# A change to a kernel

A Trainium2 kernel in raw Bass. Each change is traced through the code before it is run; then its result is given, and at the end why.

## The inputs

From the reference program:

~~~python
D_MODEL = 1024
BATCH = 1
SEQ = 512
DEPTH = 1
CTX_LEN = 256
GRID_W = 64
A_HEADS = 4
A_DK = 128
A_DV = 128
A_KW = A_HEADS * A_DK
A_VW = A_HEADS * A_DV
A_CHUNK = 64
B_WIDTH = 512
HYENA_ORDER = 2
HYENA_SHORT = 3
HYENA_EMB = 33
HYENA_BANDS = (HYENA_EMB - 1) // 2
HYENA_FFN = 64
HYENA_FAST_DECAY = 0.3
HYENA_SLOW_DECAY = 1.5
HYENA_TARGET = 1e-2
HYENA_SHIFT = 0.05
HYENA_L1_EPS = 1e-6
D_FF = 2816
N_MOD = 9
RMS_EPS = 1e-6
COL_V = 0
COL_FFW = COL_V + A_VW
COL_FBW = COL_FFW + A_KW
COL_Q = COL_FBW + A_KW
COL_G = COL_Q + A_KW
COL_HY = COL_G + A_VW
COL_MERGE = COL_HY + 3 * B_WIDTH
IN_COLS = COL_MERGE + 2 * D_MODEL
DEPTH_2 = 2
D_MIX = D_MODEL
HEAD_DIM = 64
CONV_CH = D_MIX // 4
CONV_K = 3
ATT_HEADS = D_MIX // 2 // HEAD_DIM
ATT_KV_HEADS = 2
ATT_GROUP = ATT_HEADS // ATT_KV_HEADS
WINDOW = 128
BLOCK = 128
GLA_HEADS = D_MIX // 4 // HEAD_DIM
GLA_DK = HEAD_DIM
GLA_DV = HEAD_DIM
GLA_RANK = 16
GLA_NORMALIZER = 16.0
GLA_CHUNK = 32
N_MOD_2 = 6
ROPE_BASE = 10000.0
def setup_inputs(seed=0):
    out = dict(first_inputs(seed))
    for name, value in second_inputs(seed + 1).items():
        if name != "x":
            out[name + "_2"] = value
    return out
def setup_inputs(seed=0):
    import zlib
    import numpy as np
    out = dict(_drawn_inputs(seed))
    spreads = {}
    factors = {'ctx': 8.0,
     'c_ctx': 8.0,
     'mod_b': 2.809,
     'hgrn_lb_logits': 8.0,
     'hyena_conv_b': 6.863,
     'hyena_freq1': 5.181,
     'hyena_freq2': 7.065,
     'b_mod_2': 2.707,
     'norm1_g_2': 3.669,
     'norm2_g_2': 18.112,
     'attn_sink_2': 64.0,
     'gla_gate_b_2': 5.022,
     'gla_norm_g_2': 37.866,
     'final_norm_g_2': 21.373}
    for name, (base, spread) in spreads.items():
        noise = np.random.default_rng([zlib.crc32(name.encode()), seed]).standard_normal(out[name].shape)
        drawn = base * np.exp(spread * noise) if base else spread * noise
        out[name] = __import__('jax').numpy.asarray(drawn.astype(out[name].dtype))
    for name, factor in factors.items():
        out[name] = (out[name] * factor).astype(out[name].dtype)
    return out
~~~

## The kernel

This version passes the check below. Parts that the changes do not touch are left out, as marked.

~~~python
import itertools
from contextlib import ExitStack
from contextlib import contextmanager
import numpy as np
import concourse.bass as bass
from concourse import mybir
ALU = mybir.AluOpType
ACT = mybir.ActivationFunctionType
AX = mybir.AxisListType
F32 = mybir.dt.float32
F32R = mybir.dt.float32r
U8 = mybir.dt.uint8
I32 = mybir.dt.int32
P = 128
D = 1024
# ... lines 16 to 28 left out
RING = 4
RAW = 2
# ... lines 31 to 45 left out
class Tally:
# ... lines 47 to 49 left out
    def now(self, name, more=0, share=1):
        base = self.n.get(name, 0) // share + more
        per = self.per.get(name, 0) // share
        return self.i * per + base if self.i is not None and per else base
    def passed(self, name, count=1):
        self.n[name] = self.n.get(name, 0) + count
    def next(self, name, count=1):
        self.passed(name, count)
        return self.now(name)
    @contextmanager
    def turns(self, i, turns, **per):
        before = dict(self.n)
        self.i, self.per = i, per
        yield
        for name in set(self.n) | set(per):
            grew = self.n.get(name, 0) - before.get(name, 0)
# ... lines 66 to 76 left out
    def read(self, kind, back=1, more=2):
        base = (self.n.get(kind, 0) - back) // 2 + more
        per = self.per.get(kind, 0) // 2
        return self.i * per + base if self.i is not None and per else base
def memory_map():
    at = {}
# ... lines 83 to 85 left out
        at[name] = top
        top += (words + 7) // 8 * 8
    for name, words in (
# ... lines 89 to 91 left out
        ("raw", RING * D), ("wr_hi", RING * D), ("wr_lo", RING * D),
# ... lines 93 to 97 left out
def build(nc, ins, out):
# ... lines 99 to 101 left out
    with ExitStack() as ctx:
        def at(name, shape, words, dt=F32, parts=P):
# ... lines 104 to 128 left out
        raw = fixed("raw", [RING, D])
        wr_hi = fixed("wr_hi", [RING, D], F32R)
        wr_lo = fixed("wr_lo", [RING, D], F32R)
# ... lines 132 to 150 left out
        fa = at("fa0", [2, 2, 512], A["xx_hi"] + 2048), at("fa1", [2, 2, 512], A["raw"])
        early_mods = (raw[:, RAW, :], raw[:, RAW + 1, :], at("early2", [D], A["wr_hi"]), at("early3", [D], A["wr_hi"] + D),
# ... lines 153 to 165 left out
        ed = (arena("ed0", [2, 2, 512], 9088), at("ed1", [2, 2, 512], A["wr_hi"] + 2 * D))
# ... lines 167 to 169 left out
        fabs = at("fabs", [2, 2, 512], A["wr_lo"])
        fsum = at("fsum", [4, 512], A["wr_lo"] + 2 * D)
# ... lines 172 to 181 left out
        def unit_space(tag, w, toks, nsub):
# ... lines 183 to 189 left out
            ex = (arena(f"{tag}_ex0", [toks], w), arena(f"{tag}_ex1", [toks], w + toks),
                  at(f"{tag}_ex2", [toks], A["raw"] + RAW * D))
# ... lines 192 to 207 left out
        def gate_at(i):
            g, i = i // 4, i % 4
            return hyp[:, 3 * g + i, :] if i < 3 else raw[:, RAW + g // 2, g % 2 * NX:(g % 2 + 1) * NX]
# ... lines 211 to 217 left out
        gP = (arena("gP0", [2 * NT], 10 * NT), at("gP1", [2 * NT], A["raw"] + RAW * D))
# ... lines 219 to 258 left out
        assert n_tiles % RING == 0 and RING % RAW == 0
# ... lines 260 to 264 left out
        tile_hi = semaphore("tile_hi")
        tile_lo = semaphore("tile_lo")
# ... lines 267 to 291 left out
        hid_ready = semaphore("hid_ready")
# ... lines 293 to 323 left out
        y_ready = semaphore("y_ready")
# ... lines 325 to 352 left out
        landed = [semaphore(f"landed{s}") for s in range(RAW)]
# ... lines 354 to 359 left out
        query_ready, other_ready, level_ready = semaphore("query_ready"), semaphore("other_ready"), semaphore("level_ready")
        k_stored = [semaphore(f"k_stored{s}") for s in range(5)]
        def tile_slot(tally):
            return tally.n.get("tile_used", 0) % RING
        def pe_tile(pe, tally, groups, order=None, half_done=None):
            s = tile_slot(tally)
            pe.wait_ge(tile_lo, tally.now("tile_used", 1))
            last = None
            for gi, blocks in enumerate(groups):
                slot = tally.take("group")
                pe.wait_ge(slot_free[slot], tally.free("group", 1))
                for bi, (j, spans) in enumerate(blocks):
                    if order is not None and gi == 0:
                        pe.wait_ge(order[0], order[1] + bi + 1)
                    w_hi, w_lo = wr_hi[:, s, j * P:(j + 1) * P], wr_lo[:, s, j * P:(j + 1) * P]
# ... lines 375 to 379 left out
                if half_done is not None and gi == 0:
# ... lines 381 to 383 left out
        def pe_pair(pe, tally, steps, spans, order):
# ... lines 385 to 389 left out
            for k, t in itertools.product(range(steps), range(2)):
                if k == 0:
                    pe.wait_ge(tile_lo, tally.now("tile_used", t + 1))
# ... lines 393 to 395 left out
                w = (s + t) % RING
                w_hi, w_lo = wr_hi[:, w, k * P:(k + 1) * P], wr_lo[:, w, k * P:(k + 1) * P]
# ... lines 398 to 406 left out
        def pe_x_step(pe, tally, k, with_ctx):
            s = tile_slot(tally)
            if k == 0:
                pe.wait_ge(tile_lo, tally.now("tile_used", 1))
                pe.wait_ge(slot_free[tally.place("group")], tally.free("group"))
            slot = tally.place("group")
            w_hi, w_lo = wr_hi[:, s, k * P:(k + 1) * P], wr_lo[:, s, k * P:(k + 1) * P]
# ... lines 414 to 444 left out
        def pe_x_tiles(pe, tally, count, with_ctx, order=None, spans=x_spans):
            for n in range(count):
                pe_tile(pe, tally, [[(k, spans(k, with_ctx)) for k in range(KC)]], order if n == 0 else None)
        def split_tile(act, tally):
            ahead = tally.n["tile_used"] - 1 + RING
            if tally.i is None and ahead >= n_tiles:
                return
            s = ahead % RING
            want = 16 * (ahead // RAW + 1)
            if tally.i is not None:
                want = tally.i * (16 * tally.per["tile_used"] // RAW) + want
            act.wait_ge(tile_used, tally.now("tile_used"))
            act.wait_ge(landed[s % RAW], want)
            act.activation(wr_hi[:, s, :], raw[:, s % RAW, :], ACT.Copy).then_inc(tile_hi, 1)
            act.wait_ge(tile_hi, tally.next("tile_hi"))
        def dve_low_tile(dve, tally):
            ahead = tally.n["tile_used"] - 1 + RING
            if tally.i is None and ahead >= n_tiles:
                return
            s = tally.n.get("tile_hi", 0) % RING
            dve.wait_ge(tile_hi, tally.next("tile_hi"))
            dve.tensor_tensor(wr_lo[:, s, :], raw[:, s % RAW, :], wr_hi[:, s, :], ALU.subtract).then_inc(tile_lo, 1)
        def act_proj(act, tally, dst, n, func=ACT.Copy, done=None):
# ... lines 468 to 480 left out
        def skip_tiles(tally, tiles, groups=None):
            tally.passed("tile_used", tiles)
            tally.passed("group", tiles if groups is None else groups)
# ... lines 484 to 490 left out
        def dve_mod_tile(dve, tally, j, vectors, product):
            place = tally.place("mod_used")
            want = 16 * (tally.n.get("mod_used", 0) // 2 + 1 - NFREQ)
            if tally.i is not None:
                want = tally.i * (16 * tally.per["mod_used"] // 2) + want
            dve.wait_ge(mod_landed[place], want)
            dve_mod_products(dve, tally, raw[:, RAW + place, :], cb, modacc[:, j, :], vectors, product)
# ... lines 498 to 525 left out
        def pe_spread(pe, tally, first, n, groups=1):
# ... lines 527 to 537 left out
        def pe_square_sums(pe, tally, squares, n, step=(ssq_step, "ssq_step"), ready=(sq_ready, "sq_ready")):
# ... lines 539 to 608 left out
        def act_norm(act, tally, with_ctx, shift=0, final=False, both=False, ffn=False):
# ... lines 610 to 654 left out
        def pe_norm(pe, tally, with_ctx, squares):
            parted = with_ctx and squares is tile_squares
# ... lines 657 to 673 left out
        def dve_norm(dve, tally, with_ctx, shift=0, scale=0, gain=None, final=None, both=False, before=None, ffn=False):
            n = NT if with_ctx else NX
            if final is None:
# ... lines 677 to 679 left out
                if gain is not None:
# ... lines 681 to 686 left out
            if before is not None:
                before()
            if both or final is not None:
                tally.take("misc_done")
                dve.wait_ge(root_ready, tally.next("root_ready"))
            if final is None and not both:
# ... lines 693 to 695 left out
            def low(m):
# ... lines 697 to 699 left out
                ins = dve.scalar_tensor_tensor(out=dst, in0=in_two(xt[:, m % 2, 0:NX]),
                                               scalar=mods[:, 8 * shift + m, 0:1], in1=high,
                                               op0=ALU.add, op1=ALU.subtract)
                if with_ctx:
                    ins = dve.scalar_tensor_tensor(out=dst_ctx, in0=in_two(xt[:, m % 2, NX:NT]),
                                                   scalar=mods[:, 8 * shift + m, 1:2], in1=high_ctx,
                                                   op0=ALU.add, op1=ALU.subtract)
                ins.then_inc(x_ready, 1)
                dve.wait_ge(x_ready, tally.next("x_ready"))
            for m in range(KC):
                if final is not None:
# ... lines 711 to 730 left out
            if final is None:
# ... lines 732 to 743 left out
        def pe_ffn(pe, tally, with_ctx):
            x_before = tally.n.get("x_ready", 0)
            tally.passed("x_ready", KC)
            for third, F in enumerate(F_THIRDS):
# ... lines 748 to 751 left out
                with pe.Fori(0, turns) as i, tally.turns(i, turns, tile_used=4, group=4):
                    pe_x_tiles(pe, tally, 4, with_ctx, spans=xa_spans)
                before = tally.n.get("hid_ready", 0)
                tally.passed("hid_ready", F)
                with pe.Fori(0, 2) as i, tally.turns(i, 2, tile_used=4, group=4):
                    for q in range(4):
                        pe_tile(pe, tally, [[(k, hid_spans(k, with_ctx)) for k in range(F)]],
                                (hid_ready, before) if q == 0 else None)
        def act_ffn(act, tally, with_ctx, both=False):
            n = NT if with_ctx else NX
            for third, F in enumerate(F_THIRDS):
                with act.Fori(0, F // 2) as i, tally.turns(i, F // 2, tile_used=4, group=4, tile_hi=4, hhi_ready=2):
# ... lines 764 to 794 left out
                else:
                    with act.Fori(0, 2) as i, tally.turns(i, 2, tile_used=4, group=4, tile_hi=4):
# ... lines 797 to 799 left out
        def dve_ffn(dve, tally, with_ctx, gate, factor, plan=None, both=False):
            n = NT if with_ctx else NX
            bias, m0, loops, which = plan or (0, 0, (0,) * 6, 0)
            if plan is not None:
                dve.wait_ge(cb_ready, which + 1)
            for third, F in enumerate(F_THIRDS):
                vectors = loops[2 * third]
                with dve.Fori(0, F // 2) as i, tally.turns(i, F // 2, tile_used=4, group=4, hhi_ready=2, hid_ready=2, tile_hi=4,
                                                           mod_used=4 if vectors else 0, dve_step=4 * vectors - 3 if vectors else 0):
                    for q in range(2):
# ... lines 810 to 823 left out
                        dve.tensor_tensor(hid[1][:, bass.ds(i * 2 + q, 1), 0:n], ff_raw[:, q:q + 1, 0:n],
                                          hid[0][:, bass.ds(i * 2 + q, 1), 0:n], ALU.subtract).then_inc(hid_ready, 1)
# ... lines 826 to 858 left out
                else:
                    with dve.Fori(0, 2) as i, tally.turns(i, 2, tile_used=4, group=4, mod_used=4 if vectors else 0,
                                                          tile_hi=4, dve_step=4 * vectors - 3 if vectors else 0):
# ... lines 862 to 866 left out
        def dve_residual(dve, tally, slot, m, with_ctx, before=H, wide=False, last=False):
            for v, (a, b) in enumerate(((0, NX), (NX, NT))[:2 if with_ctx else 1]):
# ... lines 869 to 876 left out
                else:
                    ins = dve.scalar_tensor_tensor(out=H[:, bass.ds(m, 1), a:b], in0=gslot(slot)[:, a:b].unsqueeze(1),
                                                   scalar=hgv[:, bass.ds(m, 1), v], in1=before[:, bass.ds(m, 1), a:b],
# ... lines 880 to 1107 left out
        def dve_cum(dve, tally, U):
            bw = U["bw"]
            cum, lf = U["cum"][:, :], U["lf"][:, :]
            if not bw:
# ... lines 1112 to 1114 left out
                dve.tensor_tensor(chunks(U["ek"][:, :]), last, chunks(cum), ALU.subtract).then_inc(decay_in, 1)
                dve.wait_ge(decay_in, tally.next("decay_in"))
            else:
# ... lines 1118 to 1120 left out
                dve.tensor_tensor(U["ek"][:, :], fwd, lf, ALU.subtract).then_inc(dve_step, 1)
                dve.wait_ge(dve_step, tally.next("dve_step"))
                total = chunks(fwd)[:, :, CH - 1:CH].broadcast_to([P, ALLCH, CH])
                dve.tensor_tensor(chunks(cum), total, chunks(U["ek"][:, :]), ALU.subtract).then_inc(decay_in, 1)
                dve.wait_ge(decay_in, tally.next("decay_in"))
        def dve_seam(dve, tally, U, li, toks):
# ... lines 1127 to 1132 left out
            dve.tensor_tensor(x, cum, a, ALU.subtract).then_inc(ex_in, 1)
# ... lines 1134 to 1142 left out
        def dve_unit(dve, tally, U, q, k, nsub, toks, oacc, ahead, head, clear=False):
# ... lines 1144 to 1178 left out
            elif clear:
# ... lines 1180 to 1197 left out
                    ins = dve.scalar_tensor_tensor(out=dst, in0=U["S"][:, n_, :], scalar=U["dec"][:, c:c + 1], in1=src,
                                                   op0=ALU.mult, op1=ALU.add)
# ... lines 1200 to 1213 left out
            if head is not None:
                head()
            put(nl - 1)
            if head is not None:
# ... lines 1218 to 1282 left out
        def act_head_norm(act, tally, count, n, width, squares, oacc, gates, out_pair, first, before, between):
# ... lines 1284 to 1287 left out
            before()
# ... lines 1289 to 1295 left out
        def dve_head_norm(dve, tally, count, n, oacc, gates, w, out_pair, first, gates_ready):
# ... lines 1297 to 1302 left out
            def low(h):
                dve.wait_ge(ohi_ready, tally.next("ohi_ready"))
                dve.tensor_tensor(out_pair[1][:, first + h, 0:n], gates[:, h, 0:n], out_pair[0][:, first + h, 0:n],
                                  ALU.subtract).then_inc(mix_ready, 1)
# ... lines 1307 to 1390 left out
        def act_filters(act, tally):
# ... lines 1392 to 1412 left out
            def split(s):
                act.wait_ge(landed[s % RAW], 16 * (s // RAW + 1))
                act.activation(wr_hi[:, s, :], raw[:, s % RAW, :], ACT.Copy).then_inc(tile_hi, 1)
                act.wait_ge(tile_hi, tally.next("tile_hi"))
# ... lines 1417 to 1483 left out
        def pool_filters(pool):
            pool.memset(ssq_first[:, :], 0.0).then_inc(ssq_step, 1)
            def pairs(q):
# ... lines 1487 to 1495 left out
                for i, op in enumerate((ALU.add, ALU.subtract)):
                    nc.gpsimd.tensor_tensor(dst[:, i, :, :], rows[:, :, 0, :], rows[:, :, 1, :], op
                                            ).then_inc(pairs_ready, 1)
            def fold(q):
                o, pair = q // 2, q % 2
                pool.wait_ge(pairs_ready, 2 * q + 2)
                for i, op in enumerate((ALU.add, ALU.subtract)):
# ... lines 1503 to 1526 left out
            pool.wait_ge(tile_lo, 2)
            for s in (2, 3):
                pool.wait_ge(tile_hi, s + 1)
                nc.gpsimd.tensor_tensor(wr_lo[:, s, :], raw[:, s % RAW, :], wr_hi[:, s, :],
                                        ALU.subtract).then_inc(tile_lo, 1)
        def dve_filters(dve, tally):
# ... lines 1533 to 1535 left out
            def argument(layer):
# ... lines 1537 to 1546 left out
                dve.tensor_scalar(fk[:, :], fk[:, :], MAGIC, None, ALU.subtract).then_inc(dve_step, 1)
# ... lines 1548 to 1595 left out
            def low(s):
                dve.wait_ge(tile_hi, s + 1)
                dve.tensor_tensor(wr_lo[:, s, :], raw[:, s % RAW, :], wr_hi[:, s, :], ALU.subtract).then_inc(tile_lo, 1)
# ... lines 1599 to 1626 left out
        def pe_values(pe, tally, count, vt, order=None):
# ... lines 1628 to 1706 left out
        def act_hgrn(act, tally):
# ... lines 1708 to 1720 left out
            for u in range(8):
                def hy_tile(i):
                    act_proj(act, tally, hyp[:, i, :], NX)
                def ahead(li, nxt=u + 1, u=u, hy0=at_hy):
# ... lines 1725 to 1728 left out
                    elif li == 6 and HY_TILES[u] == 3:
# ... lines 1730 to 1732 left out
                    elif nxt < 8 and li == 3:
                        split_tile(act, tally)
                    elif nxt < 8 and li == 5:
                        act_log_forget(act, tally, nxt)
                    elif nxt < 8 and li == 6:
# ... lines 1738 to 1759 left out
        def dve_hgrn(dve, tally):
# ... lines 1761 to 1764 left out
            dve.tensor_tensor(lb[:, 0, :], a, lb[:, 2, :], ALU.subtract).then_inc(dve_step, 1)
            dve.wait_ge(dve_step, tally.next("dve_step"))
            dve.tensor_tensor(lb[:, 1, :], b, lb[:, 2, :], ALU.subtract).then_inc(lb_in, 1)
# ... lines 1768 to 1790 left out
            for u in range(8):
                def ahead(li, nxt=u + 1):
# ... lines 1793 to 1800 left out
                    elif nxt < 8 and li == 6:
# ... lines 1802 to 1827 left out
            def low(h):
                dve.wait_ge(ohi_ready, tally.next("ohi_ready"))
                dve.tensor_tensor(oab[1][:, h, :], g1s[:, h, :], oab[0][:, h, :], ALU.subtract).then_inc(mix_ready, 1)
# ... lines 1831 to 1920 left out
        def dve_fold(dve, tally, src):
            dve.tensor_tensor(hfold[:, 0, 1:256], src[:, 1:256], src[:, 511:256:-1], ALU.add).then_inc(hv_ready, 1)
            dve.tensor_tensor(hfold[:, 1, 1:256], src[:, 1:256], src[:, 511:256:-1], ALU.subtract
# ... lines 1924 to 1926 left out
        def dve_hyena(dve, tally, finish):
            for g in range(4):
                hv = hvs[g % 2]
                skip_tiles(tally, 4)
                for o in range(2):
# ... lines 1932 to 1964 left out
                    dve.tensor_tensor(hY[:, 0:4, :], hY[:, 0:4, :], K[:, 4:8, :], ALU.subtract).then_inc(dve_step, 1)
# ... lines 1966 to 1982 left out
                    dve.tensor_tensor(v[:, 511:256:-1], v[:, 511:256:-1], odd[:, 1:256], ALU.subtract
# ... lines 1984 to 1996 left out
                dve.tensor_tensor(oab[1][:, 4 + g, :], hv[:, 0, :], oab[0][:, 4 + g, :], ALU.subtract
                    ).then_inc(mix_ready, 1)
                dve.wait_ge(mix_ready, tally.next("mix_ready"))
        def pe_merge(pe, tally):
# ... lines 2001 to 2003 left out
            with pe.Fori(0, 2) as i, tally.turns(i, 2, tile_used=4, group=8):
# ... lines 2005 to 2007 left out
            before = tally.n.get("y_ready", 0)
            tally.passed("y_ready", KC)
            with pe.Fori(0, 2) as i, tally.turns(i, 2, tile_used=4, group=4):
                for q in range(4):
                    pe_tile(pe, tally, [[(k, spans(yy, k)) for k in range(KC)]], (y_ready, before) if q == 0 else None)
# ... lines 2013 to 2025 left out
        def dve_merge(dve, tally):
# ... lines 2027 to 2031 left out
            for m in range(KC):
# ... lines 2033 to 2047 left out
                dve.tensor_tensor(yy[1][:, m, :], a, yy[0][:, m, :], ALU.subtract).then_inc(y_ready, 1)
# ... lines 2049 to 2077 left out
        def pe_gla(pe, tally, toks):
# ... lines 2079 to 2101 left out
            before = None
            for i in range(4):
# ... lines 2104 to 2107 left out
                for pos in range(len(LEVELS)):
                    pe_gated_level(pe, tally, U, pos)
                    pe_between(pe, tally, kinds, pos)
                    if before is not None and pos == 0:
                        turned = pe_gated_turn(pe, tally, before, keys_ready)
                    elif before is not None and pos == 2:
                        pe_gated_states(pe, tally, before, turned)
                    elif before is not None and pos == 4:
                        pe_gated_values(pe, tally, before)
                before, keys_ready = U, tally.next("level_ready", 2)
            turned = pe_gated_turn(pe, tally, before, keys_ready)
            for k in range(KC):
                if k == 4:
                    pe_gated_states(pe, tally, before, turned)
                pe_x_step(pe, tally, k, with_ctx)
            pe_gated_values(pe, tally, before)
# ... lines 2124 to 2158 left out
            act_gated_other(act, tally, gated_unit(0, toks))
            if layer == 0:
                act.wait_ge(final_ready, tally.next("final_ready", KC))
                act.dma_start(h2_kept[:, :, 0:toks], H[:, :, 0:toks]).then_inc(h2_stored, 16)
            for t in range(2):
                act_proj(act, tally, gg[:, t, 0:toks], toks, ACT.Silu)
            act.preload_act_table_set(LOG_EXP)
            tally.passed("misc_done", 2)
            act.wait_ge(h2_stored, 16 * (layer + 1))
            def side_tile(i):
                n = toks if i < 6 else NT
                act_proj(act, tally, hx[:, i, 0:n], n)
            act.wait_ge(s_clear, tally.next("s_clear"))
            for i in range(4):
                U, after = gated_unit(i, toks), gated_unit(i + 1, toks) if i < 3 else None
                gate = (tally.take("misc_done"), tally.read("misc_done")) if i < 3 else None
                for pos in range(len(LEVELS)):
                    ms, done, read = tally.take("misc_done"), tally.now("misc_done"), tally.read("misc_done")
                    if pos == 0 and i:
                        act_gated_turn(act, tally)
                    if pos == 0 and i < 3:
                        soft(i + 1, *gate)
                    if pos == 1 and i:
                        side_tile(2 * i - 1)
                    if pos == 2 and i:
                        act_gated_states(act, tally)
                    if pos == 4 and i:
                        tally.passed("misc_done")
                    if pos == 4 and i < 3:
                        act_gated_factors(act, tally, after)
                        act_gated_other(act, tally, after)
                    if pos == 5:
                        side_tile(2 * i)
                    if pos == 4:
                        last_masked = misc_free[ms], read
                    if pos == 5:
                        act.wait_ge(*last_masked)
                    if len(LEVELS) - 1 - pos in BLOCK_LEVELS:
                        act_put(act, tally, U, len(LEVELS) - 1 - pos, 2, toks, ms, done, read)
            act_gated_turn(act, tally)
            act_gated_states(act, tally)
            tally.passed("misc_done")
            side_tile(7)
            def load_rope():
                act.dma_start(rope[:, :, :], ins["rope"]).then_inc(rope_landed, 16)
                act.preload_act_table_set(LOG_EXP)
                act_proj(act, tally, araw[:, 0, 0:toks], toks)
            def first_queries():
                act_proj(act, tally, araw[:, 1, 0:toks], toks)
            act_head_norm(act, tally, 2, toks, HD, hsq2, oacc2, gg, mo, 6, load_rope, first_queries)
        def dve_gla(dve, tally, layer, toks):
            dve.tensor_copy(small[:, 0:1], vec("final_w")).then_inc(arena_free, 1)
            dve.wait_ge(arena_free, tally.next("arena_free"))
            dve.wait_ge(lrw_hi, tally.next("lrw_hi"))
# ... lines 2213 to 2219 stand in the diff
            dve.wait_ge(misc_free[ms], tally.read("misc_done"))
            dve.wait_ge(gate_landed, 16 * (layer + 1))
            dve.tensor_copy(small[:, 0:1], vec("final_w")).then_inc(lr_ready, 1)
            dve.wait_ge(lr_ready, tally.next("lr_ready"))
            def gate(U):
                ms = tally.take("misc_done")
                dve.wait_ge(misc_done, tally.now("misc_done"))
                dve.tensor_scalar(U["T"][:, 0:NT], mslot(ms)[:, 0:NT], vec("gate_b", 4 * layer + U["u"]), None,
                                  ALU.add).then_inc(misc_free[ms], 1)
                dve.wait_ge(misc_free[ms], tally.read("misc_done"))
            def log_gate(U):
                lf = U["T"][:, 0:NT]
                dve.wait_ge(ge_ready, tally.next("ge_ready"))
                dve.scalar_tensor_tensor(out=lf, in0=lf, scalar=0.0, in1=U["K"][:, :], op0=ALU.min, op1=ALU.subtract
                    ).then_inc(dve_step, 1)
                dve.wait_ge(dve_step, tally.next("dve_step"))
            gate(gated_unit(0, toks))
            log_gate(gated_unit(0, toks))
            dve_gated_tree(dve, tally, gated_unit(0, toks))
            if layer == 0:
                dve_block_end(dve, tally)
            skip_tiles(tally, 4)
            for back in (1, 2):
                dve.wait_ge(slot_free[tally.place("group", back)], tally.read("group", back))
            dve.tensor_copy(blkf[:, :].rearrange("p (h f) -> p h f", h=2),
                            blk[:, :].unsqueeze(2).broadcast_to([P, 2, HD])).then_inc(dve_step, 1)
            dve.wait_ge(dve_step, tally.next("dve_step"))
            for t in range(2):
                dve.tensor_tensor(own[:, t, 0:toks], gq[:, t, 0:toks], gk[:, t, 0:toks], ALU.mult).then_inc(own_ready, 1)
            tally.passed("own_ready", 2)
            dve.memset(gS[:, :, :], 0.0).then_inc(s_clear, 1)
            dve.wait_ge(s_clear, tally.next("s_clear"))
            for i in range(2):
                dve.memset(gated_unit(i, toks)["P"], 0.0).then_inc(p_clear, 1)
            dve.wait_ge(p_clear, tally.next("p_clear", 2))
            dve_gated_queries(dve, tally, gated_unit(0, toks))
            for t in range(2):
                ms = tally.take("misc_done")
                dve.wait_ge(misc_done, tally.now("misc_done"))
                dve.scalar_tensor_tensor(out=oacc2[:, t, 0:toks], in0=mslot(ms)[:, 0:toks], scalar=2.0,
                                         in1=oacc2[:, t, 0:toks], op0=ALU.mult, op1=ALU.mult).then_inc(misc_free[ms], 1)
                dve.wait_ge(misc_free[ms], tally.read("misc_done"))
# ... lines 2262 to 2267 stand in the diff
                if after is not None:
                    gate(after)
                for pos in range(len(LEVELS)):
                    ms, done, read = tally.take("misc_done"), tally.now("misc_done"), tally.read("misc_done")
                    dve.wait_ge(misc_done, done)
                    dve_gated_widen(dve, tally, U, pos)
                    if len(LEVELS) - 1 - pos not in BLOCK_LEVELS:
                        dve_gated_put(dve, tally, U, pos, ms, read)
                    if before is not None and pos == 0:
                        tally.passed("misc_done")
                    elif before is not None and pos == 2:
                        freed = misc_free[tally.take("misc_done")], tally.read("misc_done")
                    elif before is not None and pos == 3:
                        dve_gated_states(dve, tally, before, *freed)
                    if after is not None and pos == 2:
                        log_gate(after)
                    elif after is not None and pos == 3:
                        dve_gated_tree(dve, tally, after)
                    if before is not None and pos == 4:
# ... lines 2287 to 2292 stand in the diff
                        dve_conv2_in(dve, tally, layer, toks, 0)
                    elif after is None and pos == 3:
                        dve_conv2_taps(dve, tally, layer, toks, 0)
                    elif after is None and pos == 4:
                        dve_conv2_out(dve, tally, toks, 0)
                        dve_conv2_in(dve, tally, layer, toks, 1)
                    elif after is None and pos == 5:
                        dve_conv2_taps(dve, tally, layer, toks, 1)
                skip_tiles(tally, 2)
                before = U
            tally.passed("misc_done")
            freed = misc_free[tally.take("misc_done")], tally.read("misc_done")
# ... lines 2305 to 2310 stand in the diff
                act.activation(mo[0][:, t, 0:toks], hx[:, 4 + t, 0:toks], ACT.Copy).then_inc(ohi_ready, 1)
                act.wait_ge(ohi_ready, tally.next("ohi_ready"))
        def dve_conv2_low(dve, tally, toks):
            for t in range(2):
                dve.wait_ge(ohi_ready, tally.next("ohi_ready"))
                dve.tensor_tensor(mo[1][:, t, 0:toks], hx[:, 4 + t, 0:toks], mo[0][:, t, 0:toks], ALU.subtract
                    ).then_inc(mix_ready, 1)
                dve.wait_ge(mix_ready, tally.next("mix_ready"))
        def conv2_parts(toks):
            return ((0, NX, 1), (NX, NT, 3))[:2 if toks == NT else 1]
        def dve_conv2_in(dve, tally, layer, toks, t):
            if t == 0:
                dve.memset(cu[:, :], 0.0).then_inc(dve_step, 1)
                dve.wait_ge(dve_step, tally.next("dve_step"))
            for a, b, sh in conv2_parts(toks):
                dve.tensor_tensor(cu[:, a + sh:b + sh], hx[:, t, a:b], hx[:, 2 + t, a:b], ALU.mult
                    ).then_inc(dve_step, 1)
                dve.wait_ge(dve_step, tally.next("dve_step"))
        def dve_conv2_taps(dve, tally, layer, toks, t):
            for a, b, sh in conv2_parts(toks):
                w = 6 * layer
                dve.tensor_scalar(cy[:, a:b], cu[:, a + sh - 1:b + sh - 1], vec("conv2_w", w + t), None,
                                  ALU.mult).then_inc(dve_step, 1)
                dve.wait_ge(dve_step, tally.next("dve_step"))
                for tap in (1, 2):
                    dve.scalar_tensor_tensor(out=cy[:, a:b], in0=cu[:, a + sh - 1 + tap:b + sh - 1 + tap],
                                             scalar=vec("conv2_w", w + 2 * tap + t), in1=cy[:, a:b],
                                             op0=ALU.mult, op1=ALU.add).then_inc(dve_step, 1)
                    dve.wait_ge(dve_step, tally.next("dve_step"))
        def dve_conv2_out(dve, tally, toks, t):
            dve.tensor_tensor(hx[:, 4 + t, 0:toks], cy[:, 0:toks], hx[:, 4 + t, 0:toks], ALU.mult
                ).then_inc(conv_ready, 1)
            dve.wait_ge(conv_ready, tally.next("conv_ready"))
        def att_items(toks):
            return [(c, s, qb) for c in range(4) for qb in range(toks // P) for s in range(2)]
        def key_parts(qb):
            ctx = [4, 5]
            if qb >= XCH:
                return [(ctx, 512)], 0
            if qb == XCH - 1:
                return [(ctx, 256), ([qb - 1, qb], 512)], 0
            local = [b for b in (qb - 1, qb, qb + 1) if b >= 0]
            return [(local, 512 - len(local) * P), (ctx, 512)], 5 - len(local)
        def key_blocks(qb):
            return [b for blocks, _ in key_parts(qb)[0] for b in blocks]
        def pe_rope(pe, tally, src, back):
            pe.wait_ge(slot_free[tally.place("group", back)], tally.read("group", back))
            place = tally.place("misc_done")
            pe.wait_ge(misc_free[place], tally.free("misc_done"))
            m = mslot(place)
            pe.matmul(m[:, 0:NX], rot[:, :], src[:, 0:NX], start=True, stop=True).then_inc(misc_done, 1)
            tally.passed("misc_done")
        def fifths_to(items, p):
            return sum(len(key_blocks(qb)) > 4 for _, _, qb in items[0:2 * p:2])
# ... lines 2365 to 2367 left out
        def pe_attention(pe, tally, toks):
# ... lines 2369 to 2392 left out
            def scores(p):
# ... lines 2394 to 2402 left out
                for blocks, col in parts:
                    n = len(blocks) * P
                    for s, place in enumerate(places):
# ... lines 2406 to 2408 left out
                        if blocks is parts[-1][0]:
# ... lines 2410 to 2507 left out
        def dve_attention(dve, tally, layer, toks):
# ... lines 2509 to 2589 left out
            def leave(c):
                dve.wait_ge(ohi_ready, tally.next("ohi_ready"))
                dve.tensor_tensor(mo[1][:, 2 + c, 0:toks], ao[:, c % 2, 0:toks], mo[0][:, 2 + c, 0:toks],
                                  ALU.subtract).then_inc(mix_ready, 1)
# ... lines 2594 to 2610 left out
        def pe_out2(pe, tally, with_ctx):
# ... lines 2612 to 2614 left out
            with pe.Fori(0, 2) as i, tally.turns(i, 2, tile_used=4, group=4):
# ... lines 2616 to 2628 left out
        def dve_out2(dve, tally, with_ctx):
# ... lines 2630 to 2634 left out
            dve.wait_ge(tile_lo, tally.n["tile_hi"])
# ... lines 2636 to 2655 left out
        def _(sp):
            for dst, src in first_sp:
                sp.dma_start(dst, src).then_inc(first_landed, 16)
            def load_tile(t):
                sp.dma_start(raw[:, t % RAW, :], ins["stream"][t]).then_inc(landed[t % RAW], 16)
            def load_mod(j):
                sp.dma_start(raw[:, RAW + j % 2, :], ins["mod_stream"][j]).then_inc(mod_landed[j % 2], 16)
            def load_early_mod(j):
                sp.dma_start(early_mod(j), ins["mod_stream"][j]).then_inc(early_landed[j % 4], 16)
            load_early_mod(0)
            for dst, src in second:
                sp.dma_start(dst, src).then_inc(second_landed, 16)
            for j in range(1, 4):
                load_early_mod(j)
            for dst, src in third[3:]:
                sp.dma_start(dst, src).then_inc(third_landed, 16)
            for j in range(4, 2 * NFREQ):
                sp.wait_ge(mod_used, j - 3)
                if j == 10:
                    sp.wait_ge(pairs_ready, 6)
                    sp.wait_ge(abs_ready, 6)
                load_early_mod(j)
                if j == 8:
                    for dst, src in tables:
                        sp.dma_start(dst, src).then_inc(tables_landed, 16)
                if j == 10:
                    sp.wait_ge(pairs_ready, 8)
                    sp.wait_ge(abs_ready, 8)
                    load_tile(0)
                    load_tile(1)
            for t in (2, 3):
                sp.wait_ge(tile_lo, t - 1)
                load_tile(t)
            mod_at, turn = 2 * NFREQ, 1
            for turns, mods_too, free in TURNS:
                if free:
                    sp.wait_ge(cb_free, free)
                with sp.Fori(turn, turn + turns) as i:
                    for s in range(RING):
                        sp.wait_ge(tile_lo, i * RING + (s - 1))
                        sp.dma_start(raw[:, s % RAW, :],
                                     ins["stream"][bass.ds(i * RING + s, 1)].rearrange("a p n -> (a p) n")
                                     ).then_inc(landed[s % RAW], 16)
                        if mods_too:
                            j = i * RING + (mod_at - RING * turn + s)
                            sp.wait_ge(mod_used, j - 1)
                            sp.dma_start(raw[:, RAW + s % 2, :],
                                         ins["mod_stream"][bass.ds(j, 1)].rearrange("a p n -> (a p) n")
                                         ).then_inc(mod_landed[s % 2], 16)
                turn += turns
                mod_at += RING * turns if mods_too else 0
            assert turn * RING == n_tiles and mod_at == ins["mod_stream"].shape[0]
            for m in range(KC):
                sp.wait_ge(final_ready, KC + m + 1)
                sp.dma_start(out[m], H[:, m, 0:NX]).then_inc(out_landed, 16)
            sp.wait_ge(out_landed, 16 * KC)
            for s in range(5):
                sp.wait_ge(k_stored[s], K_STORED[s])
        @block.gpsimd
# ... lines 2715 to 2726 stand in the diff
            pe.wait_ge(first_landed, 16 * len(first))
            for stage in STAGES:
                if stage == "filters":
                    pe_filters(pe, tally)
                elif stage == "block1_ffn1":
                    pe_norm(pe, tally, True, first_squares)
                    pe_ffn(pe, tally, True)
                elif stage == "block1_mix":
                    pe_norm(pe, tally, True, tile_squares)
                    pe_hgrn(pe, tally)
                    pe_hyena(pe, tally)
                    pe_merge(pe, tally)
                elif stage == "block1_ffn2":
                    pe_norm(pe, tally, False, merge_squares)
                    pe_ffn(pe, tally, False)
                elif stage[:-1] == "block2_mix":
                    toks = NT if stage[-1] == "0" else NX
                    if toks == NT:
                        pe_both_norms(pe, tally)
                    else:
                        pe_norm(pe, tally, True, tile_squares)
                    pe_gla(pe, tally, toks)
                    pe_attention(pe, tally, toks)
                    pe_out2(pe, tally, toks == NT)
                elif stage[:-1] == "block2_ffn":
                    with_ctx = stage[-1] == "0"
                    pe_norm(pe, tally, with_ctx, tile_squares)
                    pe_ffn(pe, tally, with_ctx)
                elif stage == "final":
                    pe_norm(pe, tally, False, tile_squares)
        @block.scalar
        def _(act):
            tally = Tally()
            for stage in STAGES:
                if stage == "filters":
                    act_filters(act, tally)
                elif stage == "block1_ffn1":
                    act_norm(act, tally, True, ffn=True)
                    for s in range(5):
                        act.wait_ge(k_stored[s], K_STORED[s])
                    act_ffn(act, tally, True)
                elif stage == "block1_mix":
                    act.dma_start(h_kept, H[:, :, 0:NX]).then_inc(h_stored, 16)
                    act_norm(act, tally, True, 3)
                    act_hgrn(act, tally)
                    act_hyena(act, tally)
                    act_merge(act, tally)
                elif stage == "block1_ffn2":
                    act.dma_start(H[:, :, NX:NT], ins["ctx2"]).then_inc(ctx2_landed, 16)
                    act_norm(act, tally, False, 6)
                    act_mod_input(act, tally, 1)
                    act_ffn(act, tally, False, both=True)
                elif stage[:-1] == "block2_mix":
                    toks = NT if stage[-1] == "0" else NX
# ... lines 2781 to 2788 left out
                elif stage[:-1] == "block2_ffn":
# ... lines 2790 to 2794 left out
                elif stage == "final":
                    act_norm(act, tally, False, final=True)
        @block.vector
        def _(dve):
            tally = Tally()
            dve.memset(small[:, 48:49], EPS).then_inc(dve_step, 1)
            dve.wait_ge(dve_step, tally.next("dve_step"))
            dve.memset(small[:, 49:50], EPS * EPS).then_inc(dve_step, 1)
            dve.wait_ge(dve_step, tally.next("dve_step"))
            dve.memset(mods[:, :, :], 0.0).then_inc(dve_step, 1)
            dve.wait_ge(dve_step, tally.next("dve_step"))
            for j, place in enumerate((*slot_free, *misc_free)):
                dve.memset(small[:, 56 + j:57 + j], 0.0).then_inc(place, 1)
            dve.wait_ge(first_landed, 16 * len(first))
            for stage in STAGES:
                if stage == "filters":
                    dve_filters(dve, tally)
                    dve.wait_ge(third_landed, 16 * len(third))
                    dve.wait_ge(tables_landed, 16 * len(tables))
                    tally.passed("tile_hi", RING)
                    tally.passed("ssq_step", KC)
                    tally.passed("sq_ready", KC)
                elif stage == "block1_ffn1":
                    dve_norm(dve, tally, True, 0, 1, ffn=True)
                    dve.wait_ge(tile_lo, RING)
                    dve_ffn(dve, tally, True, 2, 0.5, (VEC_AT["mod_b"][0], 16, (2, 2, 1, 1, 0, 1), 0))
                elif stage == "block1_mix":
                    dve_norm(dve, tally, True, 3, 4)
                    finish = dve_hgrn(dve, tally)
                    dve_hyena(dve, tally, finish)
                    dve_merge(dve, tally)
                elif stage == "block1_ffn2":
                    dve_norm(dve, tally, False, 6, 7)
                    dve_ffn(dve, tally, False, 8, 0.5, (VEC_AT["b_mod0"][0], 0, (2, 2, 2, 2, 0, 0), 1), both=True)
                elif stage[:-1] == "block2_mix":
                    layer = int(stage[-1])
                    toks = NX if layer else NT
                    if layer == 0:
                        dve.wait_ge(ctx2_landed, 16)
                    dve_norm(dve, tally, True, 0, 1, gain=vec("n1g", 8 * layer, 8), both=layer == 0)
                    dve_gla(dve, tally, layer, toks)
                    dve_conv2_low(dve, tally, toks)
                    dve_attention(dve, tally, layer, toks)
                    dve_out2(dve, tally, toks == NT)
                elif stage[:-1] == "block2_ffn":
                    layer = int(stage[-1])
                    dve_norm(dve, tally, layer == 0, 3, 4, gain=vec("n2g", 8 * layer, 8), ffn=layer == 0)
                    dve_ffn(dve, tally, layer == 0, 5, 1.0,
                            None if layer else (VEC_AT["b_mod1"][0], 0, (2, 1, 1, 1, 0, 0), 2))
                elif stage == "final":
                    dve_norm(dve, tally, False, final=vec("final2", 0, 8))
STAGES = ("filters", "block1_ffn1", "block1_mix", "block1_ffn2", "block2_mix0", "block2_ffn0", "block2_mix1",
          "block2_ffn1", "final")
TURNS = ((12, True, 0), (3, False, 0), (2, True, 0), (16, False, 0), (12, True, 1), (12, False, 0), (12, True, 2),
         (28, False, 0))
HY_TILES = (1, 1, 1, 1, 1, 1, 3, 3)
LOG_EXP = "natural_log_exp_and_others"
DFT_STEPS = ((0, 0), (0, 1), (0, 2), (1, 0), (1, 1), (1, 2), (2, 2), (2, 3), (3, 2), (3, 3),
             (4, 2), (4, 3), (4, 0), (4, 1), (5, 2), (5, 3), (6, 0), (6, 1), (7, 0), (7, 1))
# ... lines 2854 to 2859 stand in the diff
PI_F = 3.14159250
K_STORED = (64, 64, 64, 64, 32)
EVEN_SUM, EVEN_DIFF, ODD_SUM, ODD_DIFF = (0, 0), (1, 0), (0, 1), (1, 1)
FILTER_STEPS = tuple((c, (*kind, pair)) for c, kinds in enumerate((
    (EVEN_SUM,), (EVEN_SUM, EVEN_DIFF), (ODD_DIFF,), (ODD_DIFF,),
    (EVEN_DIFF, EVEN_SUM), (EVEN_DIFF,), (ODD_SUM,), (ODD_SUM,)))
    for kind in kinds for pair in range(1 if c == 1 and kind == EVEN_DIFF else 2))
FILTER_ORDER = ("z1", "z2", "h00", "h02", "h01", "h03", "h10", "h12", "a0", "h11", "h13", "d00", "d01", "d02", "d03",
                "d04", "d05", "d06", "d07", "a1", "d10", "d11", "d12", "d13", "d14", "d15", "d16", "d17")
FILTER_TOKENS = np.concatenate([np.arange(256), [256], np.arange(511, 256, -1)])
ATT_SCALE = HD ** -0.5
def _tiles(w):
    n = w.shape[1] // P
    return w.reshape(KC, P, n, P).transpose(2, 1, 0, 3).reshape(n, P, D)
def _mod_tiles(w):
    return w.T.reshape(-1, P, D)
def _ffn_tiles(gate, up, down):
    out = []
    at = 0
    g, u = _tiles(gate), _tiles(up)
    for F in F_THIRDS:
        d = down[at * P:(at + F) * P].reshape(F, P, KC, P).transpose(2, 1, 0, 3).reshape(KC, P, F * P)
        t = np.concatenate([np.stack([g[at:at + F], u[at:at + F]], 1).reshape(2 * F, P, D),
                            np.pad(d, ((0, 0), (0, 0), (0, D - F * P)))], 0)
        out.append(t)
        at += F
    return out
def _cols(v):
    v = np.asarray(v)
    return v.reshape(-1, P).T
def _tables():
    t = {}
    eye = np.eye(P, dtype=np.float32)
    t["ident"], t["ones"] = eye, np.ones((P, P), np.float32)
    idx = np.arange(P)
    t["blk"] = (idx[:, None] // HD == np.arange(2)[None, :]).astype(np.float32)
    r = np.zeros((P, P), np.float32)
    for m in range(P):
        if m % 32 < 16:
            r[m + 16, m] = -1.0
        else:
            r[m - 16, m] = 1.0
    t["rot"] = r
    t["reset"] = np.broadcast_to((np.arange(NT) % CH != 0).astype(np.float32), (P, NT)).copy()
    mk = np.zeros((P, 2, 8, HD), np.int32)
    s, q = idx[:, None], idx[None, :]
    for li, b in enumerate(LEVELS):
        same = s // (2 * b) == q // (2 * b)
        first_s, first_q = (s // b) % 2 == 0, (q // b) % 2 == 0
        later, earlier = ~first_q[0], first_q[0]
        mk[:, 0, li] = (same & first_s)[:, later]
        mk[:, 1, li] = (same & ~first_s)[:, earlier]
    t["masks"] = mk
# ... lines 2913 to 2942 left out
    S = -np.sin(a)
# ... lines 2944 to 2989 left out
    pos = np.where((h // 32 == 0)[:, None], row[None], col[None])
# ... lines 2991 to 3075 left out
~~~

## The check

Each version is built for the chip and then run in the instruction-level simulator with its race detector on. The run must end, and the outputs must be finite and agree with the reference within bounds. A version can fail by a data race, a semaphore race, a deadlock, NaN or inf, wrong values, a read of memory that it has not written, or a refusal by the build. The simulator fills memory that was never written with NaN and refuses most reads of bytes that still belong to an earlier tile. The race detector takes semaphore waits and drains, with what follows from them, as order. Queue order serves between TensorE's matmuls and transposes, except in the row-tile case below; on another engine it does not order a compute instruction's write after an earlier compute instruction's read, whatever the distance. It also counts as data races, when nothing orders them, two engines on one PSUM bank and 32-partition quadrant, reads included; two matmuls from different row tiles of one tiling mode into one bank and quadrant; and two Pool instructions in which different Q7 cores both read or both write the same 16 partitions, the cores being counted from each operand's start partition. A wait on an engine's compute instruction covers its earlier compute instructions. Most reads of SBUF or PSUM bytes last written under another tensor's name are refused, padding included.

## Change 1, to the kernel above

~~~diff
--- before.py
+++ after.py
@@ -2213,7 +2213,7 @@
             dve.tensor_tensor(lrs[1][:, :, :], lrw[:, :, :], lrs[0][:, :, :], ALU.subtract).then_inc(lrw_ready, 1)
             dve.wait_ge(lrw_ready, tally.next("lrw_ready"))
             dve_values(dve, tally, 2, vtok2)
-            tally.passed("tile_hi", MIX2_TILES)
+            tally.passed("tile_hi", 8)
             ms = tally.take("misc_done")
             dve.wait_ge(misc_done, tally.now("misc_done"))
             dve.tensor_copy(lr[:, :], mslot(ms)[0:32, 0:NT]).then_inc(misc_free[ms], 1)
@@ -2262,6 +2262,12 @@
             skip_tiles(tally, 2)
             def sum_values(U):
                 dve_gated_sum(dve, tally, oacc2[:, U["t"], 0:toks], toks)
+            at_first = tally.n["tile_hi"]
+            def low_part(n):
+                s = n % RING
+                dve.wait_ge(tile_lo, n)
+                dve.wait_ge(tile_hi, tally.next("tile_hi"))
+                dve.tensor_tensor(wr_lo[:, s, :], raw[:, s % RAW, :], wr_hi[:, s, :], ALU.subtract).then_inc(tile_lo, 1)
             before = None
             for i in range(4):
                 U, after = gated_unit(i, toks), gated_unit(i + 1, toks) if i < 3 else None
@@ -2287,6 +2293,10 @@
                         sum_values(before)
                     if after is not None and pos == 5:
                         dve_gated_queries(dve, tally, after)
+                    if pos == 6:
+                        low_part(at_first + 2 * i)
+                    elif before is not None and pos == 4:
+                        low_part(at_first + 2 * i - 1)
                     if after is None and pos == 2:
                         for back in (1, 2):
                             dve.wait_ge(slot_free[tally.place("group", back)], tally.read("group", back))
@@ -2305,6 +2315,8 @@
             dve_gated_states(dve, tally, before, *freed)
             dve_conv2_out(dve, tally, toks, 1)
             sum_values(before)
+            low_part(at_first + 7)
+            tally.passed("tile_hi", 4)
             dve_head_norm(dve, tally, 2, toks, oacc2, gg, vec("gla_w", layer), mo, 6, lambda: None)
         def act_conv2(act, tally, layer, toks):
             for t in range(2):
@@ -2715,12 +2727,12 @@
         def _(pool):
             pool_filters(pool)
             for at in MIX2_FIRST:
-                pool.wait_ge(tile_lo, at + RING)
-                with pool.Fori(at // RING + 1, (at + MIX2_TILES) // RING + 1) as i:
-                    for s in range(RING):
-                        pool.wait_ge(tile_hi, i * RING + s + 1)
-                        nc.gpsimd.tensor_tensor(wr_lo[:, s, :], raw[:, s % RAW, :], wr_hi[:, s, :],
-                                                ALU.subtract).then_inc(tile_lo, 1)
+                for n in MIX2_POOL:
+                    s = n % RING
+                    pool.wait_ge(tile_lo, at + RING + n)
+                    pool.wait_ge(tile_hi, at + RING + n + 1)
+                    nc.gpsimd.tensor_tensor(wr_lo[:, s, :], raw[:, s % RAW, :], wr_hi[:, s, :], ALU.subtract
+                        ).then_inc(tile_lo, 1)
         @block.tensor
         def _(pe):
             tally = Tally()
@@ -2854,6 +2866,7 @@
 IDFT_STEPS = ((0, 0), (1, 0), (4, 0), (6, 0), (7, 0), (2, 1), (3, 1), (4, 1), (5, 1))
 IDFT_EVEN = 5
 MIX2_TILES = 20
+MIX2_POOL = (0, 1, 2, 3, 4, 5, 6, 7, 16, 17, 18, 19)
 MIX2_FIRST = (200, 296)
 MAGIC = 1.5 * 2.0 ** 23
 TWO_PI_HI = 6.28125
~~~

### Trace

**Step 1. The hunks in order.**
- `tally.passed("tile_hi", 8)` replaces a pass of `MIX2_TILES` (20) in DVE's count.
- `low_part(n)` is new: DVE waits on `tile_lo` and `tile_hi`, subtracts into `wr_lo[:, s, :]` and increments `tile_lo`.
- Calls are added at `pos == 6` (n = at_first + 2i) and at `pos == 4` with `before` set (n = at_first + 2i - 1).
- After the loop come `low_part(at_first + 7)` and `passed("tile_hi", 4)`.
- Pool's `Fori` becomes a Python loop over `MIX2_POOL`, with a `tile_lo` and a `tile_hi` wait per tile.
- `MIX2_POOL` is the constant 0..7, 16..19.

**Step 2. Does every tile get exactly one low part?** The old Pool loop for at = 200 ran i = 51..55, waiting on `tile_hi` from 205 to 224, which is tiles 204..223. DVE therefore enters with a count of 204, and `passed(8)` gives at_first = 212, provided the unseen lines in between take no `tile_hi`. They took none in the old accounting, because the later `dve.wait_ge(tile_lo, tally.n["tile_hi"])` needs 224 after a pass of 20.

DVE's calls:
- i=0: 212 at pos 6.
- i=1: 213 at pos 4, 214 at pos 6.
- i=2: 215 and 216.
- i=3: 217 and 218.
- After the loop: 219.

Pool takes 204..211 and 220..223. The sets are disjoint and complete. The total is 8 + 8 + 4 = 20, so the count leaves at 224. For at = 296 every number shifts by 96, a multiple of RING, so slots match again.

**Step 3. Do the wait values match the tiles?** In `low_part(212)`, `tile_lo` waits for 212 and `tally.next("tile_hi")` yields 213, which is tile 212's split. Each call advances by one: n=213 gives 214, and n=219 gives 220. This code is outside any `tally.turns`, so `now` returns the absolute count. Calls run in rising n, so n and the count stay in step. Slot s = n % 4 is 0 for 212, and `raw[:, s % RAW]` agrees with SP's load place. Pool's s = n % RING is right because 204 is a multiple of 4.

**Step 4. Does pos 6 exist?** The definition of `LEVELS` is left out. The mask table selects 64 columns of a 128 by 128 pattern for each b; for powers of two from 1 to 64 that gives seven levels, pos 0..6. An eighth, b = 128, would give an empty selection. Printed code reaches pos 5 at least. With only six levels, tile 212 would never get its low part; nothing printed says six, and the 128-token block suggests seven.

**Step 5. Can the two incrementers of `tile_lo` interleave?** Pool's n=0 waits for 204; n=1 waits for 205, its own increment; n=7 waits for 211. DVE's tile 212 waits for 212, which all eight Pool increments must reach. Tile 213 waits for DVE's own 213, and so on. Pool's n=16 waits for `tile_lo` 220, so it follows tile 219. After the stage, `dve_out2` waits for 224 before DVE resumes. Each value from 205 to 224 thus has one possible increment, and the chain is total. No semaphore race.

**Step 6. When does ACT split these tiles?** `split_tile` splits the tile RING ahead of the one used. Backwards from 20 tiles: values 200..201, q/k 202..205, gg 206..207, side 208..215, and four later query tiles 216..219. The leading pair and the last four are inferred. So side_tile(j) splits tile 212 + j. ACT does side_tile(2i) at pos 5, and DVE takes 212 + 2i at pos 6. ACT does side_tile(2i - 1) at pos 1, and DVE takes it at pos 4. ACT does side_tile(7) after its loop, and DVE takes 219 after its own.

**Step 7. Could DVE's new wait close a cycle with ACT or PE?** First trip: DVE at pos 6 waits for ACT's pos 5. ACT's pos 4 calls `act_gated_factors` for `after`, whose tree DVE issued at pos 3; its pos 5 wait `last_masked` comes after side_tile and concerns DVE's pos 4 read. DVE at pos 6 has already passed `misc_done` for that level, hence PE is past pos 5. Neither asks for anything behind DVE's pos 6. For i = 1, DVE's pos 4 waits only for ACT's pos 1.

PE needs `tile_lo` 213 for side 4 (ACT drains it at i=2 pos 5); DVE supplied that at i=0 pos 6. Side 5 needs tile 213's low part, from i=1 pos 4. Side 7, around the end of the loop, needs tile 215's, from i=2 pos 4. The tile of side 6 is ready from i=1 pos 6. `pe_between`'s kinds are left out, but a PE shift of a few positions stays inside these margins.

**Step 8. Can SP's loads starve ACT?** SP loads tile t after `tile_lo` t - 1, that is after tile t - 2's low part.
- Split 213 (ACT i=1 pos 1): tile 211, Pool.
- Split 214 (i=1 pos 5): tile 212, DVE i=0 pos 6.
- Split 215 (i=2 pos 1): tile 213, i=1 pos 4.
- Split 217 (i=3 pos 1): tile 215, i=2 pos 4.
- Split 218 (i=3 pos 5): tile 216, i=2 pos 6.
- Split 219 (after the loop): tile 217, i=3 pos 4.
- Split 221: tile 219, which DVE emits before `dve_head_norm`.

All suppliers are earlier. The TURNS entries covering tiles 184..231 and 280 onwards have `mods_too` False, so no `mod_used` wait intervenes.

**Step 9. Tail.** `low_part(219)` waits for ACT's side_tile(7), which follows `act_gated_turn` and `act_gated_states`. DVE has run `dve_gated_states`, `dve_conv2_out` and `sum_values` by then. Nothing ACT needs for side_tile(7) is printed after that call; Pool's 220 then waits for split 220, from the first query tile.

**Step 10. Are the memory accesses ordered?** `wr_lo` slot 0 for tile 212 was last read by PE for tile 208. ACT waits on `tile_used` 209 before splitting 212, and DVE waits on `tile_hi` 213, so the order carries over. Pool's old write there is covered by `tile_lo` 212. `raw[:, 0, :]` is read by DVE and reloaded by SP only after `tile_lo` 213. ACT rewrites `wr_hi` slot 0 for tile 216 after PE used 212, which required `tile_lo` 213. The aliased `ex2`, `gP1` and gate areas start at raw + RAW*D, outside slots 0 and 1.

**Step 11. Are the operands legal?** The same subtract already runs on DVE in `dve_low_tile`, with SBUF operands of width D over all partitions. The Trainium skill's VectorE page ties its hang to two SBUF inputs starting in different quadrants; here both start at partition 0. Contention with GpSimd, per its SBUF page, costs time only. Pool's operands all start at partition 0, so each core keeps its own 16 partitions.

**Step 12. Weighing.** No fault was found. The riskiest access is DVE's write of `wr_lo` slot 0 for tile 212, closed by `dve.wait_ge(tile_hi, tally.next("tile_hi"))` behind ACT's `tile_used` wait. The remaining doubts are `LEVELS` and the unseen PE placement, which would show as a hang. The forecast is a pass.

Verdict before the run: it passes the check (chance of passing: 87 in 100).

### Result

The version passed the check. It also gave the right result on a Trainium2 chip.

## Why change 1 passed

A near version failed with a data race:

~~~text
RaceCondition: Single-core race (core 0)
READ(raw_69) without proper synchronization with prior op WRITE(raw_69) that updates landed0 to 1632, but this READ only waited on landed0 >= 1616. The prior op is SDMA packets on HWDGE queue of SP (qSPDynamicHW) engines 0,1,2,3,4,5,6,7,8,9,10,11,12,13,14,15 (#333 on engine 0).
Prior Instruction I-556 :  SP DMACopy out=[dt.float32@raw_69_set:[[4096, 128], [1, 1024]], R64[SP_bcreg0_lo:SP_bcreg0_hi]] in=[dt.float32@in_stream_set:R[SP_tmp_554][[1024, 128], [1, 1024]], R64[SP_bcreg0_lo:SP_bcreg0_hi]] queue=qSPDynamicHW mode=Copy oob_is_err=True cce_op=AluOpType.bypass single_packet=False ant_dge_precooked=True  update:S[landed0]+=16
[cut]
~~~

From that version to this one:

~~~diff
--- before.py
+++ after.py
@@ -2729,7 +2729,7 @@
             for at in MIX2_FIRST:
                 for n in MIX2_POOL:
-                    s = (at + n) % RING
-                    pool.wait_ge(tile_lo, at + n)
-                    pool.wait_ge(tile_hi, at + n + 1)
+                    s = n % RING
+                    pool.wait_ge(tile_lo, at + RING + n)
+                    pool.wait_ge(tile_hi, at + RING + n + 1)
                     nc.gpsimd.tensor_tensor(wr_lo[:, s, :], raw[:, s % RAW, :], wr_hi[:, s, :], ALU.subtract
                         ).then_inc(tile_lo, 1)
~~~

The easiest place to break was the pairing of Pool's tiles with their counts. In `MIX2_FIRST`, 200 counts tiles used, and the split runs RING = 4 ahead, so the first tile is 204. `pool.wait_ge(tile_lo, at + RING + n)` and `pool.wait_ge(tile_hi, at + RING + n + 1)` ask for 204 and 205 at n = 0. Tile 204's load and split have then finished, and SP's reload of that raw slot (tile 206) waits for `tile_lo` 205, which is Pool's own increment.

The near version asked for 200 and 201. The slot is unchanged, since 200 and 296 are multiples of 4. The split of tile 200 had waited for `landed0` at 16 * 101 = 1616. Tile 202's load brings it to 1632, and SP issues that load once `tile_lo` reaches 201. The reader knew only 1616: exactly the message's pair.

DVE's tiles 212 to 219 fit between Pool's 211 and 220, because each `low_part` waits for its own number in `tile_lo`. Every value from 205 to 224 therefore has a single producer. The deciding rule, order by semaphore waits, is stated by the check and the message; the counts come from the code.

The trace in hindsight. The forecast was right. Steps 2, 3 and 5 decided it: 8 + 8 + 4 = 20 tiles, each with its own split, and a single chain on `tile_lo`. Step 8 carried the reload rule that the near version violates.

Step 4's seven levels, step 6's assignment of tiles 200 to 219, step 7's PE margin and step 9's source of split 220 rested on left-out lines or inference. The pass settles that tile 212 and its successors get their low parts and that no wait cycle arises in the simulator; the chip run also ended with the right result.

To carry over. When unrolling a loop whose counter carried a lookahead, recompute the first tile's landed, split and low-part counts and the reload they admit; a base short by the ring depth keeps the same slot but waits for the earlier tile. When two engines take turns on one counter and waits name the counts between, as on `tile_lo` here, check that each wait admits only the next producer.
